# A change to a kernel

A Trainium2 kernel in Tile. Each change is traced through the code before it is run; then its result is given, and at the end why.

## The reference

~~~python
import numpy as np
def setup_inputs():
    batch, seq, dim, hidden = 16, 256, 512, 2048
    return {
        "x": np.random.randn(batch, seq, dim).astype(np.float32),
        "w1": np.random.randn(dim, hidden * 2).astype(np.float32),
        "w2": np.random.randn(hidden, dim).astype(np.float32),
    }
def reference(x: np.ndarray, w1: np.ndarray, w2: np.ndarray) -> np.ndarray:
    h = x @ w1
    gate, value = np.split(h, 2, axis=-1)
    h = np.maximum(gate, 0) * value
    return (h @ w2).astype(np.float32)
import numpy as _np_drawn
_drawn = setup_inputs
def setup_inputs():
    _np_drawn.random.seed(210056761)
    return _drawn()
~~~

## The kernel

This version passes the check below.

~~~python
from contextlib import ExitStack
import concourse.bass as bass
import concourse.tile as tile
from concourse import bass_utils, mybir
from concourse._compat import with_exitstack
from concourse.masks import make_identity
dt = mybir.dt
F32, F32R, F16 = dt.float32, dt.float32r, dt.float16
ADD, SUB = mybir.AluOpType.add, mybir.AluOpType.subtract
MAX, MULT = mybir.AluOpType.max, mybir.AluOpType.mult
LE, GE, LT, ABS_MAX = (getattr(mybir.AluOpType, n) for n in ("is_le", "is_ge", "is_lt", "abs_max"))
COPY, SQUARE = mybir.ActivationFunctionType.Copy, mybir.ActivationFunctionType.Square
ENG = mybir.EngineType
P = 128
TH = 512
PERIOD = 7
NWARM = 10
NFILL = 8
NPLAIN = 2
HIGH, LOW = 512.0, 32.0
GS = 2.0 ** -19
SLOT = {"P1": 0, "P5": 1, "P2": 3, "P6": 4, "P3": 5, "P7": 9, "P4": 13}
HALF = 256
NHC = 8
@with_exitstack
def kernel_body(ctx: ExitStack, tc: tile.TileContext, x, w1, w2, out):
    nc = tc.nc
    x2 = x.flatten_outer_dims()
    out2 = out.flatten_outer_dims()
    flagpool = ctx.enter_context(tc.tile_pool(name="flagpool", bufs=1))
    flag = flagpool.tile([1, 1], dt.int32, name="flag")
    with ExitStack() as fast:
        unfit = fast_way(fast, tc, x2, w1, w2, out2, flag)
    with tc.If(unfit > 0):
        with ExitStack() as general:
            general_way(general, tc, x2, w1, w2, out2)
def general_way(ctx, tc, x2, w1, w2, out2):
    nc = tc.nc
    T, D = x2.shape
    H, DO = w2.shape
    NK, NH = D // P, H // P
    wp = ctx.enter_context(tc.tile_pool(name="g_w", bufs=1))
    xp = ctx.enter_context(tc.tile_pool(name="g_x", bufs=2))
    ps = ctx.enter_context(tc.tile_pool(name="g_ps", bufs=2, space=bass.MemoryType.PSUM))
    ident = wp.tile([P, P], F32, name="g_ident")
    make_identity(nc, ident)
    w1_sb = wp.tile([P, NK, 2 * H], F32R, name="g_w1")
    w2_sb = wp.tile([P, NH, DO], F32R, name="g_w2")
    for k in range(NK):
        for j in range(0, 2 * H, 1024):
            t = xp.tile([P, 1024], F32, name="g_t", tag="g_t")
            nc.sync.dma_start(out=t, in_=w1[k * P:(k + 1) * P, j:j + 1024])
            nc.vector.tensor_copy(out=w1_sb[:, k, j:j + 1024], in_=t)
    for h in range(NH):
        t = xp.tile([P, DO], F32, name="g_t", tag="g_t")
        nc.sync.dma_start(out=t, in_=w2[h * P:(h + 1) * P, :])
        nc.vector.tensor_copy(out=w2_sb[:, h], in_=t)
    for c in range(T // TH):
        xt = xp.tile([P, NK, TH], F32R, name="g_xt", tag="g_xt")
        for b in range(TH // P):
            t = xp.tile([P, D], F32, name="g_t", tag="g_t")
            nc.sync.dma_start(out=t, in_=x2[c * TH + b * P:c * TH + (b + 1) * P, :])
            for k in range(NK):
                p = ps.tile([P, TH], F32, name="g_p", tag="g_p")
                nc.tensor.transpose(p[:, :P], t[:, k * P:(k + 1) * P], ident)
                nc.vector.tensor_copy(out=xt[:, k, b * P:(b + 1) * P], in_=p[:, :P])
        g = xp.tile([P, NH, TH], F32R, name="g_g", tag="g_g", bufs=1)
        for h in range(NH):
            gate = ps.tile([P, TH], F32, name="g_p", tag="g_p")
            value = ps.tile([P, TH], F32, name="g_q", tag="g_q")
            for p, j in ((gate, h * P), (value, H + h * P)):
                for k in range(NK):
                    nc.tensor.matmul(p, w1_sb[:, k, j:j + P], xt[:, k, :], start=k == 0, stop=k == NK - 1)
            v = xp.tile([P, TH], F32, name="g_v", tag="g_v")
            nc.vector.tensor_copy(out=v, in_=value)
            nc.vector.scalar_tensor_tensor(out=g[:, h], in0=gate, scalar=0.0, in1=v, op0=MAX, op1=MULT)
        for b in range(TH // P):
            p = ps.tile([P, TH], F32, name="g_p", tag="g_p")
            for h in range(NH):
                nc.tensor.matmul(p[:, :DO], g[:, h, b * P:(b + 1) * P], w2_sb[:, h], start=h == 0, stop=h == NH - 1)
            o = xp.tile([P, DO], F32, name="g_o", tag="g_o")
            nc.vector.tensor_copy(out=o, in_=p[:, :DO])
            nc.sync.dma_start(out=out2[c * TH + b * P:c * TH + (b + 1) * P, :], in_=o)
def fast_way(ctx, tc, x2, w1, w2, out2, flag):
    nc = tc.nc
    T, D = x2.shape
    _, J = w1.shape
    H, DO = w2.shape
    SET = 2 * TH
    NS = T // SET
    NJ = H // P
    NP = NJ // 2
    NB = TH // P
    ctx.enter_context(tc.manual_schedule(engines={ENG.PE, ENG.DVE, ENG.Activation, ENG.Pool, ENG.SP}))
    wpool = ctx.enter_context(tc.tile_pool(name="wpool", bufs=1))
    xpool = ctx.enter_context(tc.tile_pool(name="xpool", bufs=1))
    gpool = ctx.enter_context(tc.tile_pool(name="gpool", bufs=1))
    tmp = ctx.enter_context(tc.tile_pool(name="tmp", bufs=4))
    dpool = ctx.enter_context(tc.tile_pool(name="dpool", bufs=1, space=bass.MemoryType.DRAM))
    psx = ctx.enter_context(tc.tile_pool(name="psx", bufs=3, space=bass.MemoryType.PSUM))
    psy = ctx.enter_context(tc.tile_pool(name="psy", bufs=3, space=bass.MemoryType.PSUM))
    psw = ctx.enter_context(tc.tile_pool(name="psw", bufs=2, space=bass.MemoryType.PSUM))
    w1_v = w1.rearrange("(e p) (g j) -> p e g j", p=P, g=2)
    w2_v = w2.rearrange("(hc p) n -> p hc n", p=P)
    x_v = x2.rearrange("(s b p) d -> s p b d", p=P, b=2 * NB)
    out_v = out2.rearrange("(s h b p) n -> s h b p n", p=P, b=NB, h=2)
    wr = [wpool.tile([P, 4, 2, 2 * P], F16, name=f"wr{i}") for i in range(NP)]
    wt = [wpool.tile([P, 4, 2, 2 * P], F16, name=f"wt{i}") for i in range(NP)]
    w2_sb = wpool.tile([P, NJ, DO], F16, name="w2_sb")
    v_t = {n: wpool.tile([P, NHC, HALF], F16, name=f"v_{n}") for n in ("T1", "T2", "T3", "T4")}
    x16 = {s: dpool.tile([SET, D], F16, name=f"x16_{s}") for s in range(1, NS)}
    NX = 2 * 2 * NB * NS
    NW = NX + 2 * NP
    st = wpool.tile([P, NW + NJ // 2], F32, name="st")
    W = {"B11": lambda i: wr[i][:, 0:2, 0], "B21": lambda i: wr[i][:, 2:4, 0],
         "B12": lambda i: wr[i][:, 0:2, 1], "B22": lambda i: wr[i][:, 2:4, 1],
         "T1": lambda i: wt[i][:, 0], "T2": lambda i: wt[i][:, 1],
         "T3": lambda i: wt[i][:, 2], "T4": lambda i: wt[i][:, 3]}
    V = {"B11": w2_sb[:, :NHC, :HALF], "B12": w2_sb[:, :NHC, HALF:], "B21": w2_sb[:, NHC:, :HALF], "B22": w2_sb[:, NHC:, HALF:],
         **{n: t for n, t in v_t.items()}}
    def turned(op):
        for n, i0, i1, o in (("T1", "B12", "B11", SUB), ("T2", "B22", "T1", SUB), ("T3", "B22", "B12", SUB),
                             ("T4", "B21", "T2", SUB)):
            op(n, i0, i1, o)
    def w1_ops(i):
        turned(lambda n, a, b, o: nc.gpsimd.tensor_tensor(W[n](i), W[a](i), W[b](i), op=o))
    def w2_ops():
        turned(lambda n, a, b, o: nc.gpsimd.tensor_tensor(V[n], V[a], V[b], op=o))
    warm = tmp.tile([P, 2, TH], F32, name="warm", tag="tmp")
    warm_b = warm.rearrange("p a t -> p (a t)").bitcast(F16)
    nc.vector.memset(warm[:, 0], 0.0)
    ident = wpool.tile([P, P], F16, name="ident")
    def idle(n):
        for _ in range(n):
            t = psy.tile([P, TH], F32, name="Y", tag="Y")
            nc.tensor.matmul(t, warm_b[:, :P], warm_b[:, :TH], start=True, stop=True)
    def x_tiles():
        o = {f"A{h}": xpool.tile([P, 4, TH], F16, name=f"x_A{h}") for h in (1, 2)}
        for h in (1, 2):
            for k in (1, 2):
                o[f"A{h}{k}"] = o[f"A{h}"][:, 2 * k - 2:2 * k]
        for n in ("S1", "S2", "S3", "S4"):
            o[n] = xpool.tile([P, 2, TH], F16, name=f"x_{n}")
        return o
    SUMS = (("S1", "A21", "A22", ADD), ("S2", "S1", "A11", SUB), ("S4", "A12", "S2", SUB), ("S3", "A11", "A21", SUB))
    def x_sums(o):
        for n, i0, i1, op in SUMS:
            yield nc.vector.tensor_tensor(o[n], o[i0], o[i1], op=op)
    def look(t, at, of):
        sq = tmp.tile([P, 1024], F16, name="sq", tag="sq", bufs=1)
        sq = sq[:, :of] if len(t.shape) == 2 else sq[:, :of].rearrange("p (a b) -> p a b", a=t.shape[1])
        nc.scalar.activation(sq, t, SQUARE, scale=(P / of) ** 0.5, accum_out=st[:, at:at + 1])
    WX = {"P1": ("B11", "A11"), "P2": ("B21", "A12"), "P3": ("B22", "S4"), "P4": ("T4", "A22"),
          "P5": ("T1", "S1"), "P6": ("T2", "S2"), "P7": ("T3", "S3")}
    class Block:
        def __init__(self, xo, g, jb):
            self.xo, self.g, self.jb = xo, g, jb
        def mm(self, name, ps, fresh):
            wn, xn = WX[name]
            js = slice(self.jb % 2 * P, self.jb % 2 * P + P)
            for b in range(2):
                nc.tensor.matmul(ps, W[wn](self.jb // 2)[:, b, js], self.xo[xn][:, b, :],
                                 start=fresh and b == 0, stop=b == 1, skip_group_check=True)
        def P1(self):
            self.X = psx.tile([P, TH], F32, name="X", tag="X")
            self.mm("P1", self.X, True)
            self.Y = psy.tile([P, TH], F32, name="Y", tag="Y")
            nc.scalar.copy(out=self.Y, in_=self.X)
        def P5(self):
            self.W = psw.tile([P, TH], F32, name="W", tag="W")
            self.mm("P5", self.W, True)
            pu = tmp.tile([P, 2, TH], F32, name="pu", tag="tmp")
            self.p5, self.u2 = pu[:, 0], pu[:, 1]
            nc.scalar.activation(self.p5, self.W, COPY, scale=GS)
        def P2(self):
            self.mm("P2", self.X, False)
        def P6(self):
            self.mm("P6", self.Y, False)
            nc.scalar.activation(self.u2, self.Y, COPY, scale=GS)
        def P3(self):
            self.mm("P3", self.W, False)
            cc = tmp.tile([P, 2, TH], F32, name="cc", tag="tmp")
            self.c12, self.c22 = cc[:, 0], cc[:, 1]
            nc.vector.scalar_tensor_tensor(out=self.c12, in0=self.W, scalar=GS, in1=self.u2, op0=MULT, op1=ADD)
            nc.vector.scalar_tensor_tensor(out=self.g[:, self.jb, :TH], in0=self.X, scalar=0.0,
                                           in1=self.c12, op0=MAX, op1=MULT)
        def P7(self):
            self.mm("P7", self.Y, False)
            nc.vector.scalar_tensor_tensor(out=self.c22, in0=self.Y, scalar=GS, in1=self.p5, op0=MULT, op1=ADD)
        def P4(self):
            self.mm("P4", self.Y, False)
            nc.vector.scalar_tensor_tensor(out=self.g[:, self.jb, TH:], in0=self.Y, scalar=0.0,
                                           in1=self.c22, op0=MAX, op1=MULT)
    class Plain:
        def __init__(self, g, jb):
            self.g, self.jb = g, jb
        def products(self, h, a1, a2):
            js = slice(self.jb % 2 * P, self.jb % 2 * P + P)
            X = psx.tile([P, TH], F32, name="X", tag="X")
            Wt = psw.tile([P, TH], F32, name="W", tag="W")
            for a, gate, value in ((a1, "B11", "B12"), (a2, "B21", "B22")):
                for ps, wn in ((X, gate), (Wt, value)):
                    for b in range(2):
                        nc.tensor.matmul(ps, W[wn](self.jb // 2)[:, b, js], a[:, b, :], start=a is a1 and b == 0,
                                         stop=a is a2 and b == 1)
            v = tmp.tile([P, 2, TH], F32, name="v", tag="tmp")[:, 0]
            nc.scalar.activation(v, Wt, COPY, scale=GS)
            nc.vector.scalar_tensor_tensor(out=self.g[:, self.jb, h * TH:(h + 1) * TH], in0=X, scalar=0.0,
                                           in1=v, op0=MAX, op1=MULT)
    def g_ops(g, gs):
        q = {"A11": g[:, :NHC, :TH], "A12": g[:, NHC:, :TH], "A21": g[:, :NHC, TH:], "A22": g[:, NHC:, TH:]}
        return {**q, **gs}
    def g_sum(eng, go, n, h0, h1):
        for m, i0, i1, op in SUMS:
            if m == n:
                eng.tensor_tensor(go[n][:, h0:h1], go[i0][:, h0:h1], go[i1][:, h0:h1], op=op)
    def mm2_stream(s, go):
        last = s == NS - 1
        S = {}
        def mm(name, b, ps, fresh):
            vn, gn = WX[name]
            for k in range(NHC):
                nc.tensor.matmul(ps, go[gn][:, k, b * P:(b + 1) * P], V[vn][:, k, :], start=fresh and k == 0,
                                 stop=k == NHC - 1, skip_group_check=True)
                if k < NHC - 1:
                    yield
        def take(pool, nm):
            return pool.tile([P, TH], F32, name=nm, tag=nm)[:, :HALF]
        def step(name, b):
            d = S.setdefault(b, {})
            if name == "P1":
                d["X"] = take(psx, "X")
                yield from mm("P1", b, d["X"], True)
                d["Y"] = take(psy, "Y")
                nc.scalar.copy(out=d["Y"], in_=d["X"])
            elif name == "P5":
                d["W"] = take(psw, "W")
                yield from mm("P5", b, d["W"], True)
                d["pu"] = tmp.tile([P, 2, TH], F32, name="pv", tag="tmp")[:, :, :HALF]
                nc.scalar.activation(d["pu"][:, 0], d["W"], COPY, scale=1 / GS)
            elif name == "P2":
                yield from mm("P2", b, d["X"], False)
                d["o1"] = tmp.tile([P, DO], F32, name="o", tag="o", bufs=4)
                nc.scalar.activation(d["o1"][:, :HALF], d["X"], COPY, scale=1 / GS)
            elif name == "P6":
                yield from mm("P6", b, d["Y"], False)
                nc.scalar.activation(d["pu"][:, 1], d["Y"], COPY, scale=1 / GS)
            elif name == "P3":
                yield from mm("P3", b, d["W"], False)
                nc.vector.scalar_tensor_tensor(out=d["o1"][:, HALF:], in0=d["W"], scalar=1 / GS, in1=d["pu"][:, 1],
                                               op0=MULT, op1=ADD)
                nc.sync.dma_start(out=out_v[s, 0, b], in_=d["o1"])
            elif name == "P7":
                yield from mm("P7", b, d["Y"], False)
                d["o2"] = tmp.tile([P, DO], F32, name="o", tag="o", bufs=4)
                nc.vector.scalar_tensor_tensor(out=d["o2"][:, HALF:], in0=d["Y"], scalar=1 / GS, in1=d["pu"][:, 0],
                                               op0=MULT, op1=ADD)
                if last and b == NB - 1:
                    nc.sync.dma_start(out=out_v[s, 1, b, :, HALF:], in_=d["o2"][:, HALF:])
            else:
                yield from mm("P4", b, d["Y"], False)
                if last and b == NB - 1:
                    m = HALF // 2
                    nc.scalar.activation(d["o2"][:, :m], d["Y"][:, :m], COPY, scale=1 / GS)
                    nc.scalar.dma_start(out=out_v[s, 1, b, :, :m], in_=d["o2"][:, :m])
                    nc.vector.tensor_scalar(out=d["o2"][:, m:HALF], in0=d["Y"][:, m:], scalar1=1 / GS, scalar2=None,
                                            op0=MULT)
                    nc.sync.dma_start(out=out_v[s, 1, b, :, m:HALF], in_=d["o2"][:, m:HALF])
                else:
                    nc.scalar.activation(d["o2"][:, :HALF], d["Y"], COPY, scale=1 / GS)
                    nc.sync.dma_start(out=out_v[s, 1, b], in_=d["o2"])
            yield
        for b in range(0, NB, 2):
            for name in ("P1", "P2", "P5", "P6", "P3", "P7", "P4"):
                for c in (b, b + 1):
                    yield from step(name, c)
    MM2 = 7 * NB * NHC
    def advance(stream, n):
        for _ in range(n):
            if stream is None or next(stream, 0) == 0:
                return
    def fetch_w1(i):
        for g in range(2):
            nc.gpsimd.dma_start(out=wr[i][:, :, g], in_=w1_v[:, :, g, i * 2 * P:(i + 1) * 2 * P])
    def g_tiles():
        g = gpool.tile([P, NJ, SET], F16, name="g")
        gs = {n: gpool.tile([P, NHC, TH], F16, name=f"g_{n}") for n in ("S1", "S2", "S3", "S4")}
        return g, g_ops(g, gs)
    g, go = g_tiles()
    xn = go["S1"]
    def turn_first(o, h):
        for b in range(NB):
            pool, nm = (psx, "X") if b % 2 else (psw, "W")
            ps = pool.tile([P, 4, P], F16, name=nm, tag=nm)
            for e in range(4):
                nc.tensor.transpose(ps[:, e], xn[:, h * NB + b, e * P:(e + 1) * P], ident)
            copy = nc.scalar.copy if b % 2 else nc.vector.tensor_copy
            copy(out=o[f"A{h + 1}"][:, :, b * P:(b + 1) * P], in_=ps)
    for b in range(0, NB, 2):
        nc.gpsimd.dma_start(out=xn[:, b:b + 2], in_=x_v[0, :, b:b + 2])
    fetch_w1(0)
    make_identity(nc, ident)
    nc.gpsimd.dma_start(out=xn[:, NB:], in_=x_v[0, :, NB:])
    for i in range(1, 6):
        fetch_w1(i)
    xo = x_tiles()
    plain = [Plain(g, jb) for jb in range(NPLAIN)]
    idle(NWARM)
    turn_first(xo, 0)
    idle(NFILL)
    for p in plain:
        p.products(0, xo["A11"], xo["A12"])
    turn_first(xo, 1)
    sums = x_sums(xo)
    next(sums)
    plain[0].products(1, xo["A21"], xo["A22"])
    next(sums)
    plain[1].products(1, xo["A21"], xo["A22"])
    for _ in sums:
        pass
    def look_x(s, i):
        b = i // 2 if s == 0 else i // 2 % NB
        look(xn[:, b, i % 2 * 256:i % 2 * 256 + 256], 4 * NB * s + i, 256)
    def fetch_rows(s, h):
        t = xpool.tile([P, NB, D], F16, name="xn")
        nc.sync.dma_start(out=t, in_=x16[s][h * TH:(h + 1) * TH].rearrange("(b p) d -> p b d", p=P))
        return t
    def look_w1(i):
        look(wr[i // 2][:, :, i % 2], NX + i, 1024)
    def look_w2(i):
        look(w2_sb[:, 2 * i:2 * i + 2].rearrange("p h n -> p (h n)"), NW + i, 1024)
    def judge():
        n = st.shape[1]
        ok = wpool.tile([P, n], F32, name="ok")
        fit = wpool.tile([P, 2], F16, name="fit")
        nc.vector.tensor_scalar(out=ok, in0=st, scalar1=HIGH, scalar2=None, op0=LE)
        nc.vector.scalar_tensor_tensor(out=ok, in0=st, scalar=LOW, in1=ok, op0=GE, op1=MULT)
        nc.vector.memset(fit, 1.0)
        with nc.allow_low_precision("whole numbers below 2048"):
            nc.vector.tensor_reduce(out=fit[:, :1], in_=ok, axis=mybir.AxisListType.X, op=ADD)
        LOOKS[3, 14] = [lambda: count(fit, P * n)]
    def count(fit, n):
        ps = psx.tile([P, TH], F32, name="X", tag="X")
        nc.tensor.matmul(ps[:1, :1], fit[:, :1], fit[:, 1:], start=True, stop=True)
        nc.vector.tensor_scalar(out=flag, in0=ps[:1, :1], scalar1=n - 0.5, scalar2=None, op0=LT)
    LOOKS = {}
    def at_block(s, jb, f):
        LOOKS.setdefault((s, jb), []).append(f)
    for s in range(NS):
        for i in range(4 * NB):
            at_block(s, (4 if s == 0 else i // (2 * NB)) + i // 2, lambda s=s, i=i: look_x(s, i))
    for i in range(2 * NP):
        at_block(1 + i // NP, 8 + i % NP, lambda i=i: look_w1(i))
    for i in range(NJ // 2):
        at_block(3, 1 + i, lambda i=i: look_w2(i))
    at_block(3, 13, judge)
    def fetch_more(i):
        if i < NP:
            fetch_w1(i)
            return
        i -= NP
        if i < 4:
            nc.gpsimd.dma_start(out=w2_sb[:, 4 * i:4 * i + 4, :], in_=w2_v[:, 4 * i:4 * i + 4, :])
        elif i < 4 + NS - 1:
            s = i - 3
            nc.gpsimd.dma_start(out=x16[s], in_=x2[s * SET:(s + 1) * SET, :])
    prev = None
    TAIL = 8
    BY_DVE = 2
    queued = 6
    for s in range(NS):
        if s:
            g, go = g_tiles()
        first = NPLAIN if s == 0 else 0
        blocks = {jb: Block(xo, g, jb) for jb in range(first, NJ)}
        plan = {jb * PERIOD + at: (jb, n) for jb in blocks for n, at in SLOT.items()}
        last = NJ * PERIOD
        stream = mm2_stream(s, go)
        if s == 0:
            w1_ops(1)
        for at in range(first * PERIOD, last + PERIOD):
            if at in plan:
                jb, n = plan[at]
                if s == 0 and n == "P5" and jb % 2 == 0:
                    for _ in range(3):
                        fetch_more(queued)
                        queued += 1
                    if jb // 2 + 1 < NP:
                        w1_ops(jb // 2 + 1)
                    else:
                        w2_ops()
                        w1_ops(0)
                getattr(blocks[jb], n)()
                if n == "P1" and s and jb == 4:
                    xn = fetch_rows(s, 1)
                if n == "P6":
                    for f in LOOKS.get((s, jb), ()):
                        f()
                if n == "P4" and s:
                    if jb < NHC:
                        g_sum(nc.gpsimd, go, "S3", jb, jb + 1)
                    elif jb < NJ - BY_DVE:
                        for m in ("S1", "S2", "S4"):
                            g_sum(nc.gpsimd, go, m, jb - NHC, jb - NHC + 1)
            elif at >= last:
                advance(stream, 4)
            else:
                advance(prev, 4)
        if s == 0:
            for m in ("S1", "S2", "S4", "S3"):
                for h in (0, NHC // 2):
                    g_sum(nc.vector, go, m, h, h + NHC // 2)
        else:
            for m in ("S1", "S2", "S4"):
                g_sum(nc.vector, go, m, NHC - BY_DVE, NHC)
        done = 20
        if s + 1 < NS:
            xo = x_tiles()
            for h in range(2):
                for k in range(2):
                    nc.sync.dma_start_transpose(out=xo[f"A{h + 1}{k + 1}"],
                                                in_=x16[s + 1][h * TH:(h + 1) * TH, k * 256:k * 256 + 256])
            xn = fetch_rows(s + 1, 0)
            advance(stream, 100)
            for _ in x_sums(xo):
                pass
            advance(stream, MM2 - TAIL - 100 - done)
        else:
            unfit = nc.values_load(flag[0:1, 0:1], min_val=0, max_val=1,
                                   skip_runtime_bounds_check_because="a comparison wrote it")
            advance(stream, MM2)
        prev = stream
    return unfit
_INS = ['x', 'w1', 'w2']
_OUTS = [((16, 256, 512), 'float32')]
def kernel(**inputs):
    import numpy as _np
    import concourse.bacc as _bacc
    import concourse.tile as _tile
    from concourse import mybir as _mybir
    from concourse.bass_utils import run_bass_kernel_spmd as _run
    nc = _bacc.Bacc("TRN2", target_bir_lowering=False, num_devices=1)
    arrays, args = {}, []
    for name in _INS:
        a = _np.ascontiguousarray(inputs[name])
        if a.dtype.kind in "iu":
            a = a.astype(_np.int64)
        arrays[f"in_{name}_dram"] = a
        args.append(nc.dram_tensor(f"in_{name}_dram", a.shape, _mybir.dt.from_np(a.dtype), kind="ExternalInput").ap())
    for i, (shape, dtype) in enumerate(_OUTS):
        dt = _mybir.dt.from_np(_np.dtype(dtype))
        args.append(nc.dram_tensor(f"out_{i}_dram", shape, dt, kind="ExternalOutput").ap())
    with _tile.TileContext(nc) as tc:
        kernel_body(tc, *args)
    r = _run(nc, [arrays], core_ids=[0])
    got = tuple(r.results[0][f"out_{i}_dram"] for i in range(len(_OUTS)))
    return got[0]
~~~

## The check

Each version is built for the chip and then run in the instruction-level simulator with its race detector on. The run must end, and the outputs must be finite and agree with the reference within bounds. A version can fail by a data race, a semaphore race, a deadlock, NaN or inf, wrong values, a read of memory that it has not written, or a refusal by the build. The simulator fills memory that was never written with NaN and refuses most reads of bytes that still belong to an earlier tile. Tile gives a tile its slot at its first write; tiles of one tag take their slots in the order in which the code first writes them, while other ready work may be reordered; a deadlock over slots is found when the kernel is built.

## Change 1, to the kernel above

~~~diff
--- before.py
+++ after.py
@@ -14,9 +14,9 @@
 P = 128
 TH = 512
 PERIOD = 7
-NWARM = 10
-NFILL = 8
-NPLAIN = 2
+NWARM = 7
+NFILL = 4
+NPLAIN = 4
 HIGH, LOW = 512.0, 32.0
 GS = 2.0 ** -19
 SLOT = {"P1": 0, "P5": 1, "P2": 3, "P6": 4, "P3": 5, "P7": 9, "P4": 13}
@@ -31,7 +31,7 @@
     flag = flagpool.tile([1, 1], dt.int32, name="flag")
     with ExitStack() as fast:
         unfit = fast_way(fast, tc, x2, w1, w2, out2, flag)
-    with tc.If(unfit > 0):
+    with tc.If(unfit > 0, preferred_fallthrough_block=False):
         with ExitStack() as general:
             general_way(general, tc, x2, w1, w2, out2)
 def general_way(ctx, tc, x2, w1, w2, out2):
@@ -104,32 +104,42 @@
     w2_v = w2.rearrange("(hc p) n -> p hc n", p=P)
     x_v = x2.rearrange("(s b p) d -> s p b d", p=P, b=2 * NB)
     out_v = out2.rearrange("(s h b p) n -> s h b p n", p=P, b=NB, h=2)
-    wr = [wpool.tile([P, 4, 2, 2 * P], F16, name=f"wr{i}") for i in range(NP)]
-    wt = [wpool.tile([P, 4, 2, 2 * P], F16, name=f"wt{i}") for i in range(NP)]
+    CHUNKS = ((0, 2), (2, 2), (4, 2), (6, 2), (8, 4), (12, 4))
+    place = {jb + i: (c, i) for c, (jb, n) in enumerate(CHUNKS) for i in range(n)}
+    wr = [wpool.tile([P, 4, 2, n * P], F16, name=f"wr{c}") for c, (_, n) in enumerate(CHUNKS)]
+    wt = [wpool.tile([P, 4, 2, n * P], F16, name=f"wt{c}") for c, (_, n) in enumerate(CHUNKS)]
     w2_sb = wpool.tile([P, NJ, DO], F16, name="w2_sb")
     v_t = {n: wpool.tile([P, NHC, HALF], F16, name=f"v_{n}") for n in ("T1", "T2", "T3", "T4")}
     x16 = {s: dpool.tile([SET, D], F16, name=f"x16_{s}") for s in range(1, NS)}
     NX = 2 * 2 * NB * NS
     NW = NX + 2 * NP
     st = wpool.tile([P, NW + NJ // 2], F32, name="st")
-    W = {"B11": lambda i: wr[i][:, 0:2, 0], "B21": lambda i: wr[i][:, 2:4, 0],
-         "B12": lambda i: wr[i][:, 0:2, 1], "B22": lambda i: wr[i][:, 2:4, 1],
-         "T1": lambda i: wt[i][:, 0], "T2": lambda i: wt[i][:, 1],
-         "T3": lambda i: wt[i][:, 2], "T4": lambda i: wt[i][:, 3]}
+    def W(name, jb, n=1):
+        c, i = place[jb]
+        raw = {"B11": (0, 0), "B21": (2, 0), "B12": (0, 1), "B22": (2, 1)}
+        js = slice(i * P, (i + n) * P)
+        if name in raw:
+            e, g = raw[name]
+            return wr[c][:, e:e + 2, g, js]
+        return wt[c][:, int(name[1]) - 1, :, js]
     V = {"B11": w2_sb[:, :NHC, :HALF], "B12": w2_sb[:, :NHC, HALF:], "B21": w2_sb[:, NHC:, :HALF], "B22": w2_sb[:, NHC:, HALF:],
          **{n: t for n, t in v_t.items()}}
+    TURNS = (("T1", "B12", "B11", SUB), ("T2", "B22", "T1", SUB), ("T3", "B22", "B12", SUB), ("T4", "B21", "T2", SUB))
     def turned(op):
-        for n, i0, i1, o in (("T1", "B12", "B11", SUB), ("T2", "B22", "T1", SUB), ("T3", "B22", "B12", SUB),
-                             ("T4", "B21", "T2", SUB)):
-            op(n, i0, i1, o)
-    def w1_ops(i):
-        turned(lambda n, a, b, o: nc.gpsimd.tensor_tensor(W[n](i), W[a](i), W[b](i), op=o))
-    def w2_ops():
-        turned(lambda n, a, b, o: nc.gpsimd.tensor_tensor(V[n], V[a], V[b], op=o))
+        for t in TURNS:
+            op(*t)
+    def w1_ops(eng, jb, n):
+        turned(lambda m, a, b, o: eng.tensor_tensor(W(m, jb, n), W(a, jb, n), W(b, jb, n), op=o))
+    def w2_op(eng, name, n=1):
+        for m, a, b, o in TURNS:
+            if m == name:
+                for h in range(0, NHC, NHC // n):
+                    hs = slice(h, h + NHC // n)
+                    eng.tensor_tensor(V[m][:, hs], V[a][:, hs], V[b][:, hs], op=o)
     warm = tmp.tile([P, 2, TH], F32, name="warm", tag="tmp")
     warm_b = warm.rearrange("p a t -> p (a t)").bitcast(F16)
     nc.vector.memset(warm[:, 0], 0.0)
-    ident = wpool.tile([P, P], F16, name="ident")
+    ident = {t: wpool.tile([P, P], t, name=f"ident{k}") for k, t in enumerate((F32, F16))}
     def idle(n):
         for _ in range(n):
             t = psy.tile([P, TH], F32, name="Y", tag="Y")
@@ -143,9 +153,6 @@
             o[n] = xpool.tile([P, 2, TH], F16, name=f"x_{n}")
         return o
     SUMS = (("S1", "A21", "A22", ADD), ("S2", "S1", "A11", SUB), ("S4", "A12", "S2", SUB), ("S3", "A11", "A21", SUB))
-    def x_sums(o):
-        for n, i0, i1, op in SUMS:
-            yield nc.vector.tensor_tensor(o[n], o[i0], o[i1], op=op)
     def look(t, at, of):
         sq = tmp.tile([P, 1024], F16, name="sq", tag="sq", bufs=1)
         sq = sq[:, :of] if len(t.shape) == 2 else sq[:, :of].rearrange("p (a b) -> p a b", a=t.shape[1])
@@ -157,9 +164,8 @@
             self.xo, self.g, self.jb = xo, g, jb
         def mm(self, name, ps, fresh):
             wn, xn = WX[name]
-            js = slice(self.jb % 2 * P, self.jb % 2 * P + P)
             for b in range(2):
-                nc.tensor.matmul(ps, W[wn](self.jb // 2)[:, b, js], self.xo[xn][:, b, :],
+                nc.tensor.matmul(ps, W(wn, self.jb)[:, b], self.xo[xn][:, b, :],
                                  start=fresh and b == 0, stop=b == 1, skip_group_check=True)
         def P1(self):
             self.X = psx.tile([P, TH], F32, name="X", tag="X")
@@ -194,18 +200,21 @@
     class Plain:
         def __init__(self, g, jb):
             self.g, self.jb = g, jb
-        def products(self, h, a1, a2):
-            js = slice(self.jb % 2 * P, self.jb % 2 * P + P)
-            X = psx.tile([P, TH], F32, name="X", tag="X")
-            Wt = psw.tile([P, TH], F32, name="W", tag="W")
-            for a, gate, value in ((a1, "B11", "B12"), (a2, "B21", "B22")):
-                for ps, wn in ((X, gate), (Wt, value)):
-                    for b in range(2):
-                        nc.tensor.matmul(ps, W[wn](self.jb // 2)[:, b, js], a[:, b, :], start=a is a1 and b == 0,
-                                         stop=a is a2 and b == 1)
+        def open_x(self):
+            self.X = psx.tile([P, TH], F32, name="X", tag="X")
+        def open_w(self):
+            self.W = psw.tile([P, TH], F32, name="W", tag="W")
+        def mm(self, side, a, q, n=1):
+            ts = slice(q * 256, (q + n) * 256)
+            ps = self.W if side else self.X
+            for e in range(4):
+                name = (("B11", "B21"), ("B12", "B22"))[side][e // 2]
+                nc.tensor.matmul(ps[:, ts], W(name, self.jb)[:, e % 2], a[:, e, ts], start=e == 0, stop=e == 3,
+                                 skip_group_check=True)
+        def close(self, h):
             v = tmp.tile([P, 2, TH], F32, name="v", tag="tmp")[:, 0]
-            nc.scalar.activation(v, Wt, COPY, scale=GS)
-            nc.vector.scalar_tensor_tensor(out=self.g[:, self.jb, h * TH:(h + 1) * TH], in0=X, scalar=0.0,
+            nc.scalar.activation(v, self.W, COPY, scale=GS)
+            nc.vector.scalar_tensor_tensor(out=self.g[:, self.jb, h * TH:(h + 1) * TH], in0=self.X, scalar=0.0,
                                            in1=v, op0=MAX, op1=MULT)
     def g_ops(g, gs):
         q = {"A11": g[:, :NHC, :TH], "A12": g[:, NHC:, :TH], "A21": g[:, :NHC, TH:], "A22": g[:, NHC:, TH:]}
@@ -214,6 +223,7 @@
         for m, i0, i1, op in SUMS:
             if m == n:
                 eng.tensor_tensor(go[n][:, h0:h1], go[i0][:, h0:h1], go[i1][:, h0:h1], op=op)
+    BESIDE = {}
     def mm2_stream(s, go):
         last = s == NS - 1
         S = {}
@@ -263,72 +273,129 @@
                     m = HALF // 2
                     nc.scalar.activation(d["o2"][:, :m], d["Y"][:, :m], COPY, scale=1 / GS)
                     nc.scalar.dma_start(out=out_v[s, 1, b, :, :m], in_=d["o2"][:, :m])
-                    nc.vector.tensor_scalar(out=d["o2"][:, m:HALF], in0=d["Y"][:, m:], scalar1=1 / GS, scalar2=None,
-                                            op0=MULT)
-                    nc.sync.dma_start(out=out_v[s, 1, b, :, m:HALF], in_=d["o2"][:, m:HALF])
+                    o3 = tmp.tile([P, DO], F32, name="o", tag="o", bufs=4)[:, :m]
+                    nc.vector.tensor_scalar(out=o3, in0=d["Y"][:, m:], scalar1=1 / GS, scalar2=None, op0=MULT)
+                    nc.sync.dma_start(out=out_v[s, 1, b, :, m:HALF], in_=o3)
                 else:
                     nc.scalar.activation(d["o2"][:, :HALF], d["Y"], COPY, scale=1 / GS)
                     nc.sync.dma_start(out=out_v[s, 1, b], in_=d["o2"])
             yield
-        for b in range(0, NB, 2):
-            for name in ("P1", "P2", "P5", "P6", "P3", "P7", "P4"):
-                for c in (b, b + 1):
-                    yield from step(name, c)
+        order = [("P1", 0), ("P1", 1), ("P1", 2), ("P2", 0), ("P2", 1), ("P2", 2)]
+        order += [(n, b) for n in ("P5", "P6", "P3", "P7", "P4") for b in (0, 1)]
+        order += [("P1", 3), ("P5", 2), ("P2", 3), ("P5", 3)]
+        order += [(n, b) for n in ("P6", "P3", "P7", "P4") for b in (2, 3)]
+        for i, (n, b) in enumerate(order):
+            for f in BESIDE.get((s, i), ()):
+                f()
+            yield from step(n, b)
     MM2 = 7 * NB * NHC
     def advance(stream, n):
         for _ in range(n):
             if stream is None or next(stream, 0) == 0:
                 return
-    def fetch_w1(i):
-        for g in range(2):
-            nc.gpsimd.dma_start(out=wr[i][:, :, g], in_=w1_v[:, :, g, i * 2 * P:(i + 1) * 2 * P])
+    def fetch_w1(c, g):
+        jb, n = CHUNKS[c]
+        nc.gpsimd.dma_start(out=wr[c][:, :, g], in_=w1_v[:, :, g, jb * P:(jb + n) * P])
+    def fetch_w2(i):
+        nc.gpsimd.dma_start(out=w2_sb[:, 4 * i:4 * i + 4, :], in_=w2_v[:, 4 * i:4 * i + 4, :])
+    def cast_x(s):
+        nc.gpsimd.dma_start(out=x16[s], in_=x2[s * SET:(s + 1) * SET, :])
     def g_tiles():
         g = gpool.tile([P, NJ, SET], F16, name="g")
         gs = {n: gpool.tile([P, NHC, TH], F16, name=f"g_{n}") for n in ("S1", "S2", "S3", "S4")}
         return g, g_ops(g, gs)
     g, go = g_tiles()
-    xn = go["S1"]
-    def turn_first(o, h):
-        for b in range(NB):
-            pool, nm = (psx, "X") if b % 2 else (psw, "W")
-            ps = pool.tile([P, 4, P], F16, name=nm, tag=nm)
+    xf = go["S1"].rearrange("p a t -> p (a t)").bitcast(F32).rearrange("p (b d) -> p b d", b=NB)
+    xh = go["S2"][:, :NB]
+    wl = g[:, NJ - 4:].rearrange("p a t -> p (a t)").bitcast(F32).rearrange("p (e g j) -> p e g j", e=4, g=2)
+    def turn_pair(o, b0):
+        for b in (b0, b0 + 1):
+            ps = psw.tile([P, 4, P], F32, name="W", tag="W")
             for e in range(4):
-                nc.tensor.transpose(ps[:, e], xn[:, h * NB + b, e * P:(e + 1) * P], ident)
+                nc.tensor.transpose(ps[:, e], xf[:, b, e * P:(e + 1) * P], ident[F32])
             copy = nc.scalar.copy if b % 2 else nc.vector.tensor_copy
-            copy(out=o[f"A{h + 1}"][:, :, b * P:(b + 1) * P], in_=ps)
-    for b in range(0, NB, 2):
-        nc.gpsimd.dma_start(out=xn[:, b:b + 2], in_=x_v[0, :, b:b + 2])
-    fetch_w1(0)
-    make_identity(nc, ident)
-    nc.gpsimd.dma_start(out=xn[:, NB:], in_=x_v[0, :, NB:])
-    for i in range(1, 6):
-        fetch_w1(i)
+            copy(out=o["A1"][:, :, b * P:(b + 1) * P], in_=ps)
+    def turn_half(o, b0, copy):
+        ps = psx.tile([P, 4, 2, P], F16, name="X", tag="X")
+        for b in range(2):
+            for e in range(4):
+                nc.tensor.transpose(ps[:, e, b], xh[:, b0 + b, e * P:(e + 1) * P], ident[F16])
+        copy(out=o["A2"][:, :, b0 * P:(b0 + 2) * P], in_=ps.rearrange("p e b t -> p e (b t)"))
+    def cast_w(g_):
+        nc.scalar.copy(out=wr[0][:, :2, g_], in_=wl[:, :2, g_])
+        nc.vector.tensor_copy(out=wr[0][:, 2:, g_], in_=wl[:, 2:, g_])
+    rows = {}
+    def look_x(s, i):
+        b = i // 2
+        t = rows[s, b // 2][:, b % 2] if s else (xf, xh)[b // NB][:, b % NB]
+        look(t[:, i % 2 * 256:i % 2 * 256 + 256], 4 * NB * s + i, 256)
+    for b in (0, 2):
+        nc.sync.dma_start(out=xf[:, b:b + 2], in_=x_v[0, :, b:b + 2])
+    for g_ in range(2):
+        nc.scalar.dma_start(out=wl[:, :, g_], in_=w1_v[:, :, g_, :2 * P])
+    fetch_w1(1, 0)
+    make_identity(nc, ident[F32])
+    fetch_w1(1, 1)
+    nc.gpsimd.dma_start(out=xh[:, :2], in_=x_v[0, :, NB:NB + 2])
+    make_identity(nc, ident[F16])
+    nc.gpsimd.dma_start(out=xh[:, 2:], in_=x_v[0, :, NB + 2:])
+    for c in range(2, len(CHUNKS)):
+        for g_ in range(2):
+            fetch_w1(c, g_)
     xo = x_tiles()
     plain = [Plain(g, jb) for jb in range(NPLAIN)]
     idle(NWARM)
-    turn_first(xo, 0)
+    cast_w(0)
+    turn_pair(xo, 0)
     idle(NFILL)
+    plain[0].open_x()
+    plain[1].open_x()
+    for p in plain[:2]:
+        p.mm(0, xo["A1"], 0)
+    cast_w(1)
+    turn_pair(xo, 2)
+    for p in plain[:2]:
+        p.open_w()
+        p.mm(1, xo["A1"], 0)
+    for p in plain[:2]:
+        p.mm(0, xo["A1"], 1)
+        p.mm(1, xo["A1"], 1)
+        p.close(0)
+    for p in plain[2:]:
+        p.open_x()
+        p.open_w()
+        p.mm(0, xo["A1"], 0, 2)
+        p.mm(1, xo["A1"], 0, 2)
+        p.close(0)
+        if p is plain[2]:
+            turn_half(xo, 0, nc.vector.tensor_copy)
+    turn_half(xo, 2, nc.scalar.copy)
+    sums = list(SUMS)
+    def x_sum(o):
+        n, i0, i1, op = sums.pop(0)
+        nc.vector.tensor_tensor(o[n], o[i0], o[i1], op=op)
     for p in plain:
-        p.products(0, xo["A11"], xo["A12"])
-    turn_first(xo, 1)
-    sums = x_sums(xo)
-    next(sums)
-    plain[0].products(1, xo["A21"], xo["A22"])
-    next(sums)
-    plain[1].products(1, xo["A21"], xo["A22"])
-    for _ in sums:
-        pass
-    def look_x(s, i):
-        b = i // 2 if s == 0 else i // 2 % NB
-        look(xn[:, b, i % 2 * 256:i % 2 * 256 + 256], 4 * NB * s + i, 256)
-    def fetch_rows(s, h):
-        t = xpool.tile([P, NB, D], F16, name="xn")
-        nc.sync.dma_start(out=t, in_=x16[s][h * TH:(h + 1) * TH].rearrange("(b p) d -> p b d", p=P))
-        return t
+        p.open_x()
+        p.open_w()
+        if p is plain[0]:
+            for q in range(2):
+                p.mm(0, xo["A2"], q)
+                p.mm(1, xo["A2"], q)
+        else:
+            p.mm(0, xo["A2"], 0, 2)
+            p.mm(1, xo["A2"], 0, 2)
+        x_sum(xo)
+        if p is not plain[-1]:
+            p.close(1)
+        look_x(0, p.jb)
     def look_w1(i):
-        look(wr[i // 2][:, :, i % 2], NX + i, 1024)
+        c, o = place[i // 2 * 2]
+        look(wr[c][:, :, i % 2, o * P:(o + 2) * P], NX + i, 1024)
     def look_w2(i):
         look(w2_sb[:, 2 * i:2 * i + 2].rearrange("p h n -> p (h n)"), NW + i, 1024)
+    def fetch_rows(s, q):
+        rows[s, q] = xpool.tile([P, 2, D], F16, name=f"xn{q % 2}")
+        nc.sync.dma_start(out=rows[s, q], in_=x16[s][q * 256:(q + 1) * 256].rearrange("(b p) d -> p b d", p=P))
     def judge():
         n = st.shape[1]
         ok = wpool.tile([P, n], F32, name="ok")
@@ -338,36 +405,29 @@
         nc.vector.memset(fit, 1.0)
         with nc.allow_low_precision("whole numbers below 2048"):
             nc.vector.tensor_reduce(out=fit[:, :1], in_=ok, axis=mybir.AxisListType.X, op=ADD)
-        LOOKS[3, 14] = [lambda: count(fit, P * n)]
+        BESIDE[NS - 1, 10] = [lambda: count(fit, P * n)]
     def count(fit, n):
-        ps = psx.tile([P, TH], F32, name="X", tag="X")
+        ps = psw.tile([P, TH], F32, name="W", tag="W")
         nc.tensor.matmul(ps[:1, :1], fit[:, :1], fit[:, 1:], start=True, stop=True)
-        nc.vector.tensor_scalar(out=flag, in0=ps[:1, :1], scalar1=n - 0.5, scalar2=None, op0=LT)
+        BESIDE[NS - 1, 13] = [lambda: nc.vector.tensor_scalar(out=flag, in0=ps[:1, :1], scalar1=n - 0.5, scalar2=None,
+                                                             op0=LT)]
     LOOKS = {}
-    def at_block(s, jb, f):
-        LOOKS.setdefault((s, jb), []).append(f)
     for s in range(NS):
         for i in range(4 * NB):
-            at_block(s, (4 if s == 0 else i // (2 * NB)) + i // 2, lambda s=s, i=i: look_x(s, i))
-    for i in range(2 * NP):
-        at_block(1 + i // NP, 8 + i % NP, lambda i=i: look_w1(i))
-    for i in range(NJ // 2):
-        at_block(3, 1 + i, lambda i=i: look_w2(i))
-    at_block(3, 13, judge)
-    def fetch_more(i):
-        if i < NP:
-            fetch_w1(i)
-            return
-        i -= NP
-        if i < 4:
-            nc.gpsimd.dma_start(out=w2_sb[:, 4 * i:4 * i + 4, :], in_=w2_v[:, 4 * i:4 * i + 4, :])
-        elif i < 4 + NS - 1:
-            s = i - 3
-            nc.gpsimd.dma_start(out=x16[s], in_=x2[s * SET:(s + 1) * SET, :])
+            if s or i >= NPLAIN:
+                LOOKS[s, i] = [lambda s=s, i=i: look_x(s, i)]
+    LOOKS[0, NPLAIN].insert(0, lambda: plain[-1].close(1))
+    for s in range(NS - 1):
+        for i in range(8):
+            f = (lambda i=i + 8 * s: look_w1(i)) if s < 2 else (lambda i=i: look_w2(i))
+            BESIDE[s, 7 + 2 * i] = [f]
+    BESIDE[NS - 1, 6] = [judge]
+    verdict = []
+    BESIDE[NS - 1, 17] = [lambda: verdict.append(nc.values_load(
+        flag[0:1, 0:1], min_val=0, max_val=1, skip_runtime_bounds_check_because="a comparison wrote it"))]
     prev = None
     TAIL = 8
     BY_DVE = 2
-    queued = 6
     for s in range(NS):
         if s:
             g, go = g_tiles()
@@ -377,23 +437,28 @@
         last = NJ * PERIOD
         stream = mm2_stream(s, go)
         if s == 0:
-            w1_ops(1)
+            w1_ops(nc.gpsimd, 4, 2)
+            fetch_w2(0)
+            fetch_w2(1)
+            w1_ops(nc.gpsimd, 6, 2)
+            fetch_w2(2)
+            fetch_w2(3)
+            w1_ops(nc.gpsimd, 8, 2)
+            for c in range(1, NS):
+                cast_x(c)
+            w1_ops(nc.gpsimd, 10, 2)
+            w1_ops(nc.gpsimd, 12, 4)
+            for m in ("T1", "T2", "T3"):
+                w2_op(nc.gpsimd, m)
         for at in range(first * PERIOD, last + PERIOD):
             if at in plan:
                 jb, n = plan[at]
-                if s == 0 and n == "P5" and jb % 2 == 0:
-                    for _ in range(3):
-                        fetch_more(queued)
-                        queued += 1
-                    if jb // 2 + 1 < NP:
-                        w1_ops(jb // 2 + 1)
-                    else:
-                        w2_ops()
-                        w1_ops(0)
+                if n == "P1" and s and jb in (4, 8):
+                    fetch_rows(s, 1 + jb // 4)
+                if n == "P1" and s == 0 and jb in (10, 12, 14):
+                    g_sum(nc.gpsimd, go, "S3", jb - 10, jb - 8)
                 getattr(blocks[jb], n)()
-                if n == "P1" and s and jb == 4:
-                    xn = fetch_rows(s, 1)
-                if n == "P6":
+                if n == "P5":
                     for f in LOOKS.get((s, jb), ()):
                         f()
                 if n == "P4" and s:
@@ -407,7 +472,9 @@
             else:
                 advance(prev, 4)
         if s == 0:
-            for m in ("S1", "S2", "S4", "S3"):
+            g_sum(nc.gpsimd, go, "S3", 6, 8)
+            w2_op(nc.gpsimd, "T4")
+            for m in ("S1", "S2", "S4"):
                 for h in (0, NHC // 2):
                     g_sum(nc.vector, go, m, h, h + NHC // 2)
         else:
@@ -420,17 +487,20 @@
                 for k in range(2):
                     nc.sync.dma_start_transpose(out=xo[f"A{h + 1}{k + 1}"],
                                                 in_=x16[s + 1][h * TH:(h + 1) * TH, k * 256:k * 256 + 256])
-            xn = fetch_rows(s + 1, 0)
+            for q in range(2):
+                fetch_rows(s + 1, q)
             advance(stream, 100)
-            for _ in x_sums(xo):
-                pass
+            sums = list(SUMS)
+            for _ in SUMS:
+                x_sum(xo)
+            if s == 0:
+                w1_ops(nc.vector, 0, 2)
+                w1_ops(nc.vector, 2, 2)
             advance(stream, MM2 - TAIL - 100 - done)
         else:
-            unfit = nc.values_load(flag[0:1, 0:1], min_val=0, max_val=1,
-                                   skip_runtime_bounds_check_because="a comparison wrote it")
             advance(stream, MM2)
         prev = stream
-    return unfit
+    return verdict[0]
 _INS = ['x', 'w1', 'w2']
 _OUTS = [((16, 256, 512), 'float32')]
 def kernel(**inputs):
~~~

### Trace

1. The diff in order.
 - Constants: 7 warm matmuls, 4 fill, 4 plain blocks. `tc.If` gains a branch-layout argument.
 - `wr`/`wt` become six chunks with `place` and a function `W`. `w2_op` is split by name, and `ident` comes in F32 and F16.
 - `Plain` becomes `open_x`/`open_w`/`mm`/`close`, with two 256-column groups in some of the PSUM tiles.
 - `mm2_stream` gets a new `order` of 28 steps and the hook `BESIDE`. The last store uses a separate `o` tile.
 - The first set loads F32 into views of `S1` and `g[:, 12:]`, and F16 into `S2`. New `turn_pair`, `turn_half` and `cast_w` are added.
 - `fetch_rows` uses `xn0`/`xn1`. Looks move to P5 and `BESIDE`.
 - `count` moves from `psx` to `psw`, from block (3, 14) to stream step 10. The flag is written at step 13 and loaded at step 17.
 - Pool work is queued ahead, some S3 sums go to Pool, and T for jb 0..3 goes to DVE.

2. Chunks. `place[4]` is (2, 0), `place[10]` is (4, 2) and `place[15]` is (5, 3). `W("B21", 10, 2)` gives `wr[4][:, 2:4, 0, 256:512]`, inside a 512-wide chunk. Who writes T before P5 reads it? Set 0 starts at block 4, and `w1_ops` covers 4..15 before the loop. Blocks 0..3 first need T in set 1, and the two `nc.vector` calls precede it. All T names are written first.

3. First-set views. `S1` is 8*512 F16, 8192 bytes, so the F32 view is [P,4,512]. `g[:, 12:]` is 4*1024*2 = 8192 bytes, which is 4*2*256 F32. `wl` is read by `cast_w`, and rows 12..15 of g are overwritten by blocks 12..15, later and tracked. `xf` and `xh` are last read by look i=15 at block 15, P5, slot 106; S1 and S2 are summed after the loop. The F32 loads from sync/scalar do not cast, and the casting loads are on gpsimd, as the Trainium skill's DMA page requires. Closed.

4. Plain groups. Does the second `start` of `mm(0, A1, 1)` spoil columns 0..255? The Trainium skill's PSUM page says the first matmul clears bits over the bank, not data. Columns 0..255 received all four e before the second group opened, so nothing is added to them afterwards. The values stand. `turn_pair` fills 4*128*4 = 2048 bytes, one bank; `turn_half` fills 4*2*128*2 = 2048 bytes.

5. PSUM slots at the start. `psw` takes two tiles in `turn_pair(0)`, two in `turn_pair(2)`, then W of plain 0 and 1, each after copies that release earlier ones. `psx` holds plain 0 and 1, then plain 2, the turns and plain 3; closes come in time. The last `close(1)` is the first of `LOOKS[0, 4]`, at block 4's P5. Block 4's P1 takes an X, and its P5 takes a W before the look runs. Live W tiles at that point: plain 3's W and block 4's W, two of two; plain 2 was closed. Fits.

6. Rows. `xn0` holds q=0, read by looks 0..3; q=2 is fetched at block 4's P1. `xn1` holds q=1, read by 4..7; q=3 is fetched at block 8's P1, slot 56, after block 7's P5 at slot 50. The first reads of each tile follow its load.

7. SBUF in bytes. wr 32768, wt 32768, w2_sb 16384, v 16384, x tiles 16384, xn 4096, g 32768, gs 32768, tmp 16384, sq 2048, o 8192: 210944. st 352, ok 352, ident 512+256, fit and flag 32 each padded: 1536. The total is 212480, against about 212,800 usable. It fits by a little over 300 on this count.

8. Verdict inputs. st has 64+16+8 = 88 columns. x looks end at block 15's P5 of set 3. w1 looks run in streams 0 and 1 and w2 looks in stream 2, at steps 7..21. Each stream has 28*8 = 224 advances; all but the last 8 precede the next set. Judge at step 6 of stream 3 sees every column written.

9. Slots of `psw` in stream 3. The order by index: 0..5 are P1 and P2; 6 is P5 b=0, 7 is P5 b=1, 8 and 9 are P6, 10 is P3 b=0, 11 is P3 b=1, 12 and 13 are P7. Step 6 does `d["W"] = take(psw, "W")` for b=0 and step 7 does so for b=1. Both stay live, because P3 runs `mm("P3", b, d["W"], False)` and then the vector read of `d["W"]`. The pool has `bufs=2`.

10. When does `count` run? Judge sets `BESIDE[NS - 1, 10] = [lambda: count(fit, P * n)]`, and the hook is `for f in BESIDE.get((s, i), ()): f()` before `yield from step(n, b)`. So count is emitted before P3 b=0. It does `ps = psw.tile([P, TH], F32, name="W", tag="W")` and its matmul writes it at once. This is a third W tile while W of b=0 and b=1 are both held.

11. Can anything free a slot first? W of b=0 is released after the vector read that follows its P3 matmuls. Those are emitted after count's matmul on the same engine, and `tc.manual_schedule(engines={ENG.PE, ...})` fixes PE order to code order. The matmul of count waits for a slot; the slot waits for P3; P3 stands behind count on PE. No other tag or block helps: stream 3's block W tiles were already released. The cycle is closed.

12. Remaining points. Flag use is ordered: the comparison at step 13, the load at step 17. `verdict[0]` is appended during the full advance of stream 3. The separate `o` tile takes one of four `o` slots after earlier stores. The `tc.If` argument is not defined in the printed lines.

13. Forecast. No earlier race or wrong value shows. The slot cycle in step 11 holds on every schedule that keeps PE in code order, and Tile finds a slot deadlock at build. Deadlock is expected.

Verdict before the run: it deadlocks (chance of passing: 5 in 100).

### Result

The version deadlocked.

~~~text
DeadlockException: Deadlock detected!
Tile W_3260 (needed by I-3261, InstMatmult from kernel.py::411) is waiting for a slot of tag 'W' (without tag= or offset=, a tile's tag is its name) of pool 'psw' (bufs=2); all of that tag's slots are held by W_3220, W_3231.
If the tiles on a line above must be live at the same time, raise bufs= for their tag or give some of them another tag.
  line 523, in kernel: with _tile.TileContext(nc) as tc:
~~~

## Trying a fix

Step 11 found this fault. `W_3260` is the tile of `count`, and its writer `I-3261` is the matmul; `W_3220` and `W_3231` are W of b=0 and b=1, filling `bufs=2`. Both P3 readers must precede `count`, which index 12 gives, still ahead of the comparison at 13.

~~~diff
--- before.py
+++ after.py
@@ -406,5 +406,5 @@
         with nc.allow_low_precision("whole numbers below 2048"):
             nc.vector.tensor_reduce(out=fit[:, :1], in_=ok, axis=mybir.AxisListType.X, op=ADD)
-        BESIDE[NS - 1, 10] = [lambda: count(fit, P * n)]
+        BESIDE[NS - 1, 12] = [lambda: count(fit, P * n)]
     def count(fit, n):
         ps = psw.tile([P, TH], F32, name="W", tag="W")
~~~

At index 12 both P3 steps and their vector reads are already in code order, so `count` waits only on earlier work. Its tile is released by the comparison at 13, before W of b=2 at 17 and b=3 at 19. The load stays at 17. No space is added. The remaining risk is a fault hidden behind the build, in the last `o` tiles or in the simulated run. Chance of passing: 88 in 100.

The patched version passed the check.

The run confirms that with `count` at index 12 the version builds and passes the simulated check; it was not run on a chip. It does not show that both reads are needed. "Both P3 readers must precede `count`" is too strong: index 11 already follows the read for b=0, which frees a slot. The patch cures the fault for the check and gives up only the earlier place of the count matmul.

## Why change 1 failed

A tile's first write must not stand, in a fixed engine order, ahead of the work that frees its slot. The rule comes from the check's slot rule and `manual_schedule`, which lists PE. Before the change `count` took an X tile in `psx`, with `bufs=3`, at block 14 of the last set, and the last reads of the earlier X tiles that its slot needed were already in code order.

On a chip. The build stops while the instructions are being ordered, so no program exists and nothing reaches a chip.

The trace in hindsight. The forecast was right, by the true cause; steps 9 to 11 decided it.

One conclusion rests on a wrong detail. Step 3 says that `xf` and `xh` are last read by look i=15 at block 15. Since `look_x` picks `(xf, xh)[b // NB]` with b = i // 2, `xf` is last read by look 7, at block 7's P5 (slot 50), and only `xh` by look 15. That S1 and S2 are summed after the loop still holds.

The failing build settled nothing on the values. The patched version keeps the lines of steps 2 to 8 and passes.

To carry over. When a change inserts a tile of an existing tag into a stream whose engine order is fixed, list the tiles of that tag live at that point, and check that the work which frees a slot needs nothing that stands after the new tile's first write in that engine's order.
